# A change to a kernel

A Trainium2 kernel in raw Bass. Each change is traced through the code before it is run; then its result is given, and at the end why.

## The inputs

From the reference program:

~~~python
D_MODEL = 1024
BATCH = 1
SEQ = 256
DEPTH = 1
MIX_WIDTH = D_MODEL
HYENA_WIDTH = MIX_WIDTH // 2
HYENA_ORDER = 2
HYENA_GROUPS = 8
SHORT_CONV_WIDTH = 3
FILTER_EMB_DIM = 33
FILTER_BANDS = (FILTER_EMB_DIM - 1) // 2
FILTER_HIDDEN = 64
DECAY_TARGET = 1e-2
FAST_DECAY_PCT = 0.3
SLOW_DECAY_PCT = 1.5
ATTN_WIDTH = MIX_WIDTH - HYENA_WIDTH
ATTN_HEADS = 4
ATTN_HEAD_DIM = ATTN_WIDTH // (2 * ATTN_HEADS)
Q_BLOCK = 128
HYENA_COLS = (HYENA_ORDER + 1) * HYENA_WIDTH
IN_COLS = HYENA_COLS + 3 * ATTN_WIDTH
N_EXPERTS = 16
EC_CAPACITY_FACTOR = 2
EXPERT_FF = 2816
NORM_EPS = 1e-6
DEPTH_2 = 2
D_FF = 2816
PLE_DIM = 256
CONV_WIDTH = 3
CONV_CH = 512
S5_CH = 512
S5_GROUP = 16
S5_GROUPS = S5_CH // S5_GROUP
S5_STATE = 64
AB_IN = 3 * CONV_CH + S5_CH
N_HEADS = 8
HEAD_DIM = 128
N_KV_HEADS = 2
IDX_HEADS = 8
IDX_DIM = 64
TOPK_MAX = 256
C_SIZES = (N_HEADS * HEAD_DIM, N_KV_HEADS * HEAD_DIM, N_KV_HEADS * HEAD_DIM,
           IDX_HEADS * IDX_DIM, IDX_DIM, IDX_HEADS)
def setup_inputs(seed=0):
    out = dict(first_inputs(seed))
    for name, value in second_inputs(seed + 1).items():
        if name != "x":
            out[name + "_2"] = value
    return out
def setup_inputs(seed=0):
    import zlib
    import numpy as np
    out = dict(_drawn_inputs(seed))
    spreads = {}
    factors = {'filt_freq': 2.883,
     'hyena_norm_g': 3.883,
     'lambda_k1': 3.225,
     'lambda_k2': 2.883,
     'subln_g': 4.519,
     'ffn_norm_g': 4.702,
     'final_norm_g': 8.278,
     's5_lam_re_2': 64.0,
     's5_lam_im_2': 64.0,
     's5_log_dt_2': 64.0,
     's5_b_re_2': 64.0,
     's5_b_im_2': 64.0,
     's5_c_re_2': 64.0,
     's5_c_im_2': 64.0,
     's5_b_glu_2': 64.0,
     's5_w_glu_2': 2.764}
    for name, (base, spread) in spreads.items():
        noise = np.random.default_rng([zlib.crc32(name.encode()), seed]).standard_normal(out[name].shape)
        drawn = base * np.exp(spread * noise) if base else spread * noise
        out[name] = jnp.asarray(drawn.astype(out[name].dtype))
    for name, factor in factors.items():
        out[name] = (out[name] * factor).astype(out[name].dtype)
    return out
~~~

## The kernel

This version passes the check below. Parts that the changes do not touch are left out, as marked.

~~~python
import math
from contextlib import ExitStack
import numpy as np
import concourse.bass as bass
from concourse import mybir
F32 = mybir.dt.float32
F32R = mybir.dt.float32r
I32 = mybir.dt.int32
ALU = mybir.AluOpType
ACT = mybir.ActivationFunctionType
AX = mybir.AxisListType.X
P = 128
S = 256
ST = S // P
D = 1024
DK = D // P
EPS = 1e-6
HY = 512
HC = HY // P
NORD = 2
NF = 2 * S
FM = NF // P
EMB, HID = 33, 64
HEADS, DH = 4, 64
# ... lines 25 to 41 left out
QH, HD, KVH, IH, ID = 8, 128, 2, 8, 64
# ... lines 43 to 74 left out
class InOrder:
# ... lines 76 to 78 left out
        self.engine = engine
        return self
    def __call__(self, instruction):
        self.count += 1
        instruction.then_inc(self.done, 1)
        self.engine.wait_ge(self.done, self.count)
# ... lines 85 to 87 left out
        self.last = [-1] * WIDE
# ... lines 89 to 102 left out
        self.last[s] = n
# ... lines 104 to 122 left out
def meet(k, name, engine, i):
    engine.drain().then_inc(k.passed[name], 1)
    for other in ENGINES:
        if other != name:
            engine.wait_ge(k.passed[other], i + 1)
# ... lines 128 to 149 left out
    k.ps = stack.enter_context(nc.psum_tensor("ps", [P, 8, 512], F32))
# ... lines 151 to 155 left out
    def sem(name):
        if name not in made:
            made[name] = stack.enter_context(nc.semaphore(name))
        return made[name]
    k.sem = sem
# ... lines 161 to 167 left out
    k.hT = k.arena[:, HT0:HT0 + DK * S].rearrange("p (k s) -> p k s", k=DK)
    k.ident = fix(k, "ident")
# ... lines 170 to 179 left out
def area(core, at, width, /, **shape):
    return view(core.arena[:, R0 + at:R0 + at + width], **shape)
# ... lines 182 to 188 left out
def load_slots(k, sync, weights):
    for n, pairs in weights:
        if k.use.freed[n]:
            sync.wait_ge(k.slot_freed, k.use.freed[n])
        for dst, src in pairs:
            sync.dma_start(dst, src).then_inc(k.ready(n), 16)
# ... lines 195 to 201 left out
    step(vector.scalar_tensor_tensor(out=out, in0=n, scalar=-c1, in1=angle, op0=ALU.mult, op1=ALU.add))
    step(vector.scalar_tensor_tensor(out=out, in0=n, scalar=-c2, in1=out, op0=ALU.mult, op1=ALU.add))
    step(vector.scalar_tensor_tensor(out=out, in0=n, scalar=-c3, in1=out, op0=ALU.mult, op1=ALU.add))
# ... lines 205 to 246 left out
    b.sq = view(five(2048, 1024), n=2)
# ... lines 248 to 258 left out
def prologue(k, t, first_out):
    sem = k.sem
# ... lines 261 to 263 left out
    square_sum, root, normed = sem("ms_ready"), sem("ms_root"), sem("normed")
# ... lines 265 to 271 left out
    hy_square = sem("hy_square")
# ... lines 273 to 278 left out
    sq_put, ms_done, at_root, at_inverse = sem("sq_put"), sem("ms_done"), sem("at_root"), sem("at_inverse")
# ... lines 280 to 294 left out
    scale = DH ** -0.5
# ... lines 296 to 305 left out
    def load(sync):
        sync.dma_start(k.x, t["x"].rearrange("b (t p) d -> p (b t) d", p=P)).then_inc(x_loaded, 16)
        for dst, src in ((b.z_sb[0:EMB, :], t["zT"]), (b.w1[0:EMB, :], t["filt_w1"][0]), (b.w2[0:HID, :], t["filt_w2"][0])):
            sync.dma_start(dst, src).then_inc(small_loaded, 16)
        sync.dma_start(k.arena[:, 0:LOADED], t["fixed"]).then_inc(fixed_loaded, 16)
        sync.dma_start(k.wr, t["w_router"][0].rearrange("(k p) e -> p k e", p=P)).then_inc(sem("router_loaded"), 16)
        sync.dma_start(fix(k, "rates"), t["s5_rates"]).then_inc(sem("s5_rates_loaded"), 16)
        for n in range(DK - 2):
            sync.dma_start(slot(k, n), t["w_in_tiles"][n]).then_inc(k.ready(n), 16)
            if n == 0:
                sync.dma_start(b.w3[0:HID, :], t["filt_w3"][0]).then_inc(taps_loaded, 16)
# ... lines 317 to 324 left out
    def tensor(pe):
# ... lines 326 to 366 left out
        def frequency(i):
# ... lines 368 to 373 left out
            cols, src = (slice(mm * P, (mm + 1) * P), (b.plus if mm < 2 else b.minus)) if mm < FM else (slice(S, S + 1), b.plus)
# ... lines 375 to 378 left out
        def turn_z(o):
            if o:
                pe.wait_ge(gated, HC)
# ... lines 382 to 399 left out
        def wave_rest(o, c):
# ... lines 401 to 403 left out
            if c >= 2:
                pe.wait_ge(gated, HC * o + c - 1)
# ... lines 406 to 416 left out
        def turn(h):
# ... lines 418 to 489 left out
        for n in range(2):
            pe.wait_ge(sq_put, n + 1)
# ... lines 492 to 502 left out
        for c in range(HC):
            pe.wait_ge(hy_square, c + 1)
# ... lines 505 to 511 left out
        pe.wait_ge(gated, 2 * HC)
# ... lines 513 to 520 left out
        pe.wait_ge(mix_put, 2 + HC)
    def scalar(act):
        def high(c):
            if c % 3 == 0:
                act.wait_ge(k.ready(c // 3), 16)
            act.activation(k.w_high[:, c % HIGHS], raw(c), ACT.Copy).then_inc(win_high, 1)
        def put(c):
            act.wait_ge(column_done, c + 1)
            if c < 12:
                act.activation(b.u[:, c, :], k.ps[:, c % 3, 0:S], ACT.Identity, scale=conv_w[:, 12 + c:13 + c],
                               bias=conv_b[:, c:c + 1]).then_inc(centre_put, 1)
            else:
                act.wait_ge(freq_ready, FREQS)
                act.activation(b.qk[:, c - 12, :], k.ps[:, c % 3, 0:S], ACT.Copy).then_inc(copied, 1)
        def put_values(i):
            act.wait_ge(column_done, COLUMNS + 1 + i)
            act.activation(b.v[:, i, :], k.ps[:, 6 + i, :], ACT.Copy).then_inc(copied, 1)
# ... lines 538 to 545 left out
        def put_z(o):
            for ti in range(ST):
                act.wait_ge(z_turned, ST * o + ti + 1)
                act.activation(b.zs[:, ti, :], k.ps[:, ti, :], ACT.Copy).then_inc(z_put, 1)
        def skipped(o, c):
            act.wait_ge(gated, HC * (o - 1) + c + 1) if o else act.wait_ge(convolved, 8 + c + 1)
            act.activation(b.zsk[:, c, :], z[:, c, :], ACT.Copy,
                           scale=fix(k, "skip")[:, 4 * o + c:4 * o + c + 1]).then_inc(skip_put, 1)
        def frequency(i):
# ... lines 555 to 559 left out
            if mm < FM:
                if mm == 0:
                    act.activation(b.Kn[:, order, :], filter_bank(i), ACT.Copy)
                act.activation(b.K[:, order, mm, :], filter_bank(i), ACT.Copy).then_inc(freq_put, 1)
            else:
                act.wait_ge(freq_put, i)
                act.activation(b.Kn[0:1, order, :], filter_bank(i)[0:1, :], ACT.Copy).then_inc(freq_put, 1)
        def exponentials(h):
            act.wait_ge(score_put, h + 1)
            for n in range(4):
                act.activation(b.s[:, h % 2, n, :], b.s[:, h % 2, n, :], ACT.Exp, scale=-1.0,
                               bias=m[:, 8 + 4 * (h % 2) + n:9 + 4 * (h % 2) + n],
                               accum_out=m[:, 16 + 4 * (h % 2) + n:17 + 4 * (h % 2) + n]).then_inc(exp_done, 1)
        def turned(h):
            act.wait_ge(a_turned, h + 1)
            act.activation(b.aT[:, h % 2], k.ps[:, 6, :].rearrange("p (t s) -> p t s", t=ST), ACT.Copy).then_inc(aT_put, 1)
        def output(h):
            act.wait_ge(o_done, h + 1)
            act.activation(b.oT[:, h, :], k.ps[:, 7, 0:S], ACT.Copy).then_inc(o_put, 1)
        def square(c):
            act.wait_ge(gated, HC + c + 1)
            act.activation(b.tmp[:, c, :], z[:, c, :], ACT.Square).then_inc(hy_square, 1)
# ... lines 582 to 584 left out
        for i, kk in enumerate(KK_ORDER):
# ... lines 586 to 588 left out
            act.activation(k.hT_high[:, kk, :], x_bank(kk), ACT.Copy, scale=fix(k, "attn_g")[:, kk:kk + 1]).then_inc(hT_high, 1)
# ... lines 590 to 614 left out
        for c in range(HC):
# ... lines 616 to 620 left out
        for c in range(HC):
# ... lines 622 to 628 left out
        for n in range(2):
            act.wait_ge(o_put, HEADS)
            act.activation(b.sq[:, n, :], b.oT[:, 2 * n:2 * n + 2, :], ACT.Square).then_inc(sq_put, 1)
# ... lines 632 to 634 left out
        act.activation(at_rms, k.ps[:, 6, 0:8], ACT.Sqrt, scale=1.0 / P, bias=eps).then_inc(at_root, 1)
# ... lines 636 to 638 left out
        act.activation(b.hy_m, k.ps[:, 5, 0:4 * HC], ACT.Sqrt, bias=eps).then_inc(at_root, 1)
    def vector(dve):
        step = k.vector_order.on(dve)
# ... lines 642 to 683 left out
        def gate(o, c):
            if c == 0:
                dve.wait_ge(gated, HC * o)
            dve.wait_ge(wave_done, HC * o + c + 1)
            dve.wait_ge(skip_put, HC * o + c + 1)
# ... lines 689 to 691 left out
        def score(h):
# ... lines 693 to 695 left out
            for c in range(2):
                dve.wait_ge(score_done, 2 * h + c + 1)
                for ti in range(ST):
                    n = ST * c + ti
                    last = dve.tensor_tensor_reduce(b.s[:, h % 2, n, :], k.ps[:, SCORE_BANKS[h][c], ti * S:(ti + 1) * S],
                                                    b.bias[:, h, ti, :], -scale, 3e38, ALU.add, ALU.min,
# ... lines 702 to 721 left out
        dve.tensor_scalar(stat[:, 2:4], stat[:, 0:2], 1.0 / D, EPS, ALU.mult, ALU.add).then_inc(square_sum, 1)
# ... lines 723 to 728 left out
        for i, kk in enumerate(KK_ORDER):
# ... lines 730 to 738 left out
        for c in range(COLUMNS):
# ... lines 740 to 746 left out
            if c == 8:
                dve.wait_ge(l1_done, ST * 4)
                step(dve.reciprocal(b.inv, k.ps[:, 6, 0:NORD * HC]))
# ... lines 750 to 768 left out
        for c in range(HC):
# ... lines 770 to 783 left out
        for n in range(2):
            dve.wait_ge(inverse_turned, n + 1)
            dve.scalar_tensor_tensor(out=mixT[:, HC + 2 * n:HC + 2 * n + 2, :], in0=b.oT[:, 2 * n:2 * n + 2, :],
# ... lines 787 to 790 left out
        dve.tensor_copy(b.inverse.rearrange("p c (g d) -> p (c g) d", g=2),
                        b.hy_m.unsqueeze(2).to_broadcast([P, 4 * HC, P // 2])).then_inc(at_inverse, 1)
        for c in range(HC):
# ... lines 794 to 797 left out
    def gpsimd(pool):
# ... lines 799 to 807 left out
        for h in range(HEADS):
            pool.tensor_scalar(b.bias[:, h], b.dist, -slopes[h] / scale, None, ALU.mult).then_inc(bias_put, 1)
        for o in range(NORD):
            first, second = b.prods
            pool.wait_ge(product_put, 8 * o + 2)
            if o:
                pool.wait_ge(wave_done, HC * o)
# ... lines 815 to 820 left out
def mixer_part(k, pe, first, t, chunks, done=None):
    for half in range(2):
        for kk in chunks:
            w = slot(k, first + kk // 3)[:, (kk % 3) * D + half * 512:(kk % 3) * D + (half + 1) * 512]
            last = pe.matmul(k.ps[:, 2 * t + half, :], k.hT[:, kk, t * P:(t + 1) * P], w, start=(kk == HC),
                             stop=(kk == HC - 1), skip_group_check=True)
        if done:
            last.then_inc(done, 1)
def mixer_out(k, first, mixT, seed=None, put=None):
    out_done = k.sem("out_done")
    def tensor(pe):
        for n in range(first, first + 3):
            pe.wait_ge(k.ready(n), k.use.mark[n])
        for t in range(ST):
            for half in range(2):
                for kk in range(DK):
                    if put and (t, half) == (0, 0):
                        pe.wait_ge(put[0], put[1] + kk + 1)
                    w = slot(k, first + kk // 3)[:, (kk % 3) * D + half * 512:(kk % 3) * D + (half + 1) * 512]
# ... lines 840 to 844 left out
def routing(k, first_out):
    sem = k.sem
    out_done = sem("out_done")
    ms_ready, rt_root, r_ready, normed = sem("ms_ready"), sem("ms_root"), sem("rt_h_ready"), sem("normed")
# ... lines 849 to 872 left out
    def gather(pe, kk):
# ... lines 874 to 878 left out
        for t in range(ST):
            for part in range(2):
                last = pe.matmul(k.ps[:, 4 + kk % 4, :], h_parts[part][:, t, kk * P:(kk + 1) * P], pick[:, t, :],
                                 start=(t == 0 and part == 0), stop=(t == ST - 1 and part == 1))
        last.then_inc(xin_done, 1)
    def turn_weights(pe):
        pe.wait_ge(weight_ready, 2)
        pe.wait_ge(xin_put, DK)
        for q in range(NG):
            for t in range(ST):
                last = pe.transpose(k.ps[:, 7 - q // 2, (q % 2) * S + t * P:(q % 2) * S + (t + 1) * P],
                                    pickw[:, t, q * P:(q + 1) * P], k.ident)
# ... lines 891 to 898 left out
    def tensor(pe):
        for t in range(ST):
            mixer_part(k, pe, first_out, t, range(HC), out_done)
        pe.drain().then_inc(k.slot_freed, 3)
        for t in range(ST):
            pe.wait_ge(normed, 2 + t + 1)
            for half in range(2):
                for j in range(4):
                    kk = 4 * half + j
                    last = pe.transpose(k.ps[:, 4 + 2 * t + half, j * P:(j + 1) * P], k.x[:, t, kk * P:(kk + 1) * P], k.ident)
                last.then_inc(hT_bank, 1)
        pe.wait_ge(aff_ready, 1)
        for t in range(ST):
            for kk in range(DK):
                pe.wait_ge(xT_put, 2 * t + kk // 4 + 1)
                last = pe.matmul(k.ps[0:NE, 0, t * P:(t + 1) * P], wr[:, kk, :], k.hT[:, kk, t * P:(t + 1) * P],
                                 start=(kk == 0), stop=(kk == DK - 1))
        last.then_inc(logits_done, 1)
        pe.wait_ge(aff_ready, 2)
# ... lines 918 to 928 stand in the diff
        last.then_inc(slots_turned, 1)
        keep_busy(k, pe, 7, 1)
    def scalar(act):
        def put_turned(t):
            for half in range(2):
                act.wait_ge(hT_bank, 4 + 2 * t + half + 1)
                act.activation(k.hT[:, 4 * half:4 * half + 4, t * P:(t + 1) * P],
                               k.ps[:, 4 + 2 * t + half, :].rearrange("p (k s) -> p k s", k=4), ACT.Copy).then_inc(xT_put, 1)
        def scaled(t):
            act.activation(h[:, t, :], k.x[:, t, :], ACT.Copy, scale=m[:, 4 + t:5 + t]).then_inc(r_ready, 1)
            act.activation(h_parts[0][:, t, :], k.x[:, t, :], ACT.Copy, scale=m[:, 4 + t:5 + t]).then_inc(h_high, 1)
        put_turned(0)
        act.wait_ge(ms_ready, 2)
# ... lines 942 to 946 left out
        for t in range(ST):
            act.activation(aff[:, t, :], logit[:, t, :], ACT.Exp, bias=m[:, 6 + t:7 + t],
                           accum_out=m[:, 8 + t:9 + t]).then_inc(aff_exp, 1)
        scaled(1)
        for kk in range(DK):
            act.wait_ge(xin_done, kk + 1)
            act.activation(k.xin[:, kk, :], k.ps[:, 4 + kk % 4, :], ACT.Copy,
                           scale=fix(k, "ffn_g")[:, kk:kk + 1]).then_inc(xin_put, 1)
    def vector(dve):
        step = k.vector_order.on(dve)
# ... lines 957 to 959 left out
        for t in range(ST):
            for half in range(2):
                dve.wait_ge(out_done, 2 * t + half + 1)
                part = k.x[:, t, half * 512:(half + 1) * 512]
                last = dve.tensor_tensor(part, part, k.ps[:, 2 * t + half, :], ALU.add)
# ... lines 965 to 971 left out
        dve.tensor_scalar(m[:, 2:4], m[:, 0:2], 1.0 / D, EPS, ALU.mult, ALU.add).then_inc(ms_ready, 1)
# ... lines 973 to 1010 left out
            pool.tensor_tensor(h_parts[1][:, t, :], h[:, t, :], h_parts[0][:, t, :].bitcast(F32), ALU.subtract).then_inc(h_split, 1)
    return Stage(tensor, scalar, vector, gpsimd)
def experts(k, base, w_gate, w_up, w_down, final_norm_g, rates):
    nc = k.nc
    sem = k.sem
    x_ready, gate_up_done, silu_put, hidden_put = sem("ex_x_ready"), sem("gate_up_done"), sem("silu_put"), sem("hidden_put")
    turned, hidT_put, hidT_rest_put, down_done, y_put = sem("ex_turned"), sem("hidT_put"), sem("hidT_rest_put"), sem("down_done"), sem("y_put")
    xe = area(k, 6144, 256, k=DK)
# ... lines 1019 to 1025 stand in the diff
    mark = [k.use.landing(base + n) for n in range(per)]
    again = [k.use.landing(base + per + n) - mark[n] for n in range(per)]
    for e in range(2, NE):
        for n in range(per):
            k.use.landing(base + per * e + n)
    def load(sync):
        def expert(e):
            for n in range(per):
                s = slot(k, base + n)
                ready = k.ready(base + n)
                if isinstance(e, int) and n < WIDE:
# ... lines 1037 to 1041 left out
                    else:
                        sync.wait_ge(mix_put, 2 + HC)
                else:
                    sync.wait_ge(k.slot_freed, e * per + (base + n - WIDE + 1))
                if n < 2 * DK:
                    w, kk = (w_gate, w_up)[n % 2], n // 2
                    sync.dma_start(s[:, 0:FF], w[0, bass.ds(e, 1), kk * P:(kk + 1) * P, :].rearrange("e p f -> p (e f)")).then_inc(ready, 16)
                else:
                    first, tiles = DOWN_SLOTS[n - 2 * DK]
                    sync.dma_start(s[:, 0:tiles * D], w_down[bass.ds(e, 1), first * P * D:(first + tiles) * P * D]
# ... lines 1052 to 1059 left out
    def tensor(pe):
        pe.sem_inc(gate_up_done, 1)
        def expert(e, last_one=False, first_one=False):
# ... lines 1063 to 1067 left out
            if last_one:
                pe.wait_ge(y_put, NE)
                for n, bank in enumerate(EARLY_BANKS):
                    weighted_sum(k, pe, range(NG - 1), n // 2, n % 2, bank).then_inc(sem("sum_done"), 1)
# ... lines 1072 to 1091 left out
            for m in range(FT + 1):
                w = P if m < FT else FR
                last = pe.transpose(k.ps[0:w, 4 + m // 4, (m % 4) * P:(m % 4 + 1) * P], hidden[:, m * P:m * P + w], k.ident)
                if m == 0:
                    last.then_inc(k.slot_freed, 1)
            last = pe.transpose(k.ps[:, 5, 2 * P:3 * P], hidden[:, FG - P:FG], k.ident)
# ... lines 1098 to 1101 left out
            for n, (first, tiles) in enumerate(DOWN_SLOTS, 2 * DK):
                pe.wait_ge(k.ready(base + n), e * again[n] + mark[n])
                for i in range(first, first + tiles):
                    g, m = DOWN_TILES[i]
                    for j in range(NG):
                        last = pe.matmul(k.ps[32 * j:32 * j + CAP, 6, 0:256], hidT[:, m, 32 * g:32 * g + CAP],
                                         slot(k, base + n)[:, (i - first) * D + j * 256:(i - first) * D + (j + 1) * 256],
                                         start=(i == 0), stop=(i == len(DOWN_TILES) - 1))
                if n < per - 1:
                    last.then_inc(k.slot_freed, 1)
            last.then_inc(down_done, 1)
            pe.drain().then_inc(k.slot_freed, 1)
        expert(0, first_one=True)
        with pe.Fori(1, NE - 1) as e:
            expert(e)
# ... lines 1117 to 1123 stand in the diff
            for half in range(2):
                act.activation(silu[:, half * FH:(half + 1) * FH], k.ps[:, half, 0:FH], ACT.Silu).then_inc(silu_put, 1)
            act.wait_ge(turned, e + 1)
            act.activation(hidT[:, 0:4, :], k.ps[:, 4, :], ACT.Copy).then_inc(hidT_put, 1)
    def vector(dve):
        dve.sem_inc(y_put, 1)
        rates.vector(dve)
        k.put_weights(dve)
# ... lines 1132 to 1151 left out
        step = k.vector_order.on(dve)
        for n, bank in enumerate(EARLY_BANKS):
            dve.wait_ge(sem("sum_done"), n + 1)
            part = k.x[:, n // 2, (n % 2) * 512:(n % 2 + 1) * 512]
            step(dve.tensor_tensor(part, part, k.ps[:, bank, :], ALU.add))
# ... lines 1157 to 1159 left out
def keep_busy(k, pe, bank, count):
    for _ in range(count):
        pe.matmul(k.ps[:, bank, 0:256], k.ident, k.arena[:, 0:256], start=True, stop=True)
def weighted_sum(k, pe, parts, t, half, bank):
    for q in parts:
        last = pe.matmul(k.ps[:, bank, :], k.weightT[:, q, t * P:(t + 1) * P], k.Y[:, q, half * 512:(half + 1) * 512],
                         start=(q == parts[0]), stop=(q == parts[-1]))
    return last
class Turn:
    def __init__(self, k):
        self.k, self.x_put, self.bank = k, k.sem("x_put"), k.sem("x_turned")
    def tensor(self, pe):
        k = self.k
        pe.wait_ge(self.x_put, 2 * ST)
# ... lines 1174 to 1196 stand in the diff
        pe.wait_ge(y_put, NE + 1)
        for t in range(ST):
            for half in range(2):
                weighted_sum(k, pe, [NG - 1], t, half, 2 * t + half).then_inc(sum_done, 1)
        keep_busy(k, pe, 7, 7)
        turn.tensor(pe)
# ... lines 1203 to 1208 stand in the diff
    def vector(dve):
        step = k.vector_order.on(dve)
        for t in range(ST):
# ... lines 1212 to 1228 stand in the diff
    def __init__(self, k, sums_done, sums_before, factor, bank=4, ahead=0, seed=None, behind=None):
        sem = k.sem
        self.bank, self.ahead = bank, ahead
        self.spare = (7, 0) if bank == 4 else (7, 7)
        self.k, self.sums_done, self.sums_before, self.factor = k, sums_done, sums_before, factor
        self.seed, self.behind, self.hT_put = seed, behind, sem("hT_put")
        if seed is not None:
            k.hT_puts += 1
# ... lines 1237 to 1245 left out
    def tensor(self, pe):
        k = self.k
        keep_busy(k, pe, self.spare[0], self.ahead)
        for t in range(ST):
            if t:
                keep_busy(k, pe, self.spare[0], 3)
            for half in range(2):
                pe.wait_ge(self.normed[t], 2 * self.u + half + 1)
                for j in range(4):
                    kk = 4 * half + j
                    last = pe.transpose(k.ps[:, self.bank + 2 * t + half, j * P:(j + 1) * P], k.x[:, t, kk * P:(kk + 1) * P], k.ident)
# ... lines 1257 to 1259 left out
        elif self.seed is None:
            keep_busy(k, pe, self.spare[1], 3)
# ... lines 1262 to 1264 left out
    def copy(self, engine, write, banks):
        k = self.k
        for t, half in banks:
            engine.wait_ge(self.turned, 2 * ST * self.u + 2 * t + half + 1)
            for j in range(4):
                kk = 4 * half + j
                g, b = (fix(k, n)[:, DK * self.u + kk:DK * self.u + kk + 1] for n in ("ln_g", "ln_b"))
                last = write(k.hT[:, kk, t * P:(t + 1) * P], k.ps[:, self.bank + 2 * t + half, j * P:(j + 1) * P], g, b)
        return last
    def scalar(self, act):
        k = self.k
        for t in range(ST):
            act.wait_ge(self.var_ready, ST * self.u + t + 1)
            act.activation(self.of(t, 14), self.of(t, 14), ACT.Sqrt).then_inc(self.root, 1)
            if t == 0:
                act.wait_ge(self.ab_ready, self.u + 1)
                for half in range(2):
                    act.activation(k.x[:, 0, half * 512:(half + 1) * 512], k.ps[:, half, :], ACT.Identity,
                                   scale=self.of(0, 15), bias=self.of(0, 16)).then_inc(self.normed[0], 1)
        write = lambda out, src, g, b: act.activation(out, src, ACT.Identity, scale=g, bias=b)
        last = self.copy(act, write, [(0, 0), (0, 1)])
        if self.seed is not None:
            last.then_inc(self.hT_put, 1)
        self.copy(act, write, [(1, 0)])
    def vector(self, dve):
        k = self.k
        step = k.vector_order.on(dve)
# ... lines 1292 to 1297 left out
        def scale(t):
# ... lines 1299 to 1305 left out
        scale(0).then_inc(self.ab_ready, 1)
        statistics(1, 1)
        variance(1)
        step(scale(1))
        for half in range(2):
            dve.tensor_scalar(k.x[:, 1, half * 512:(half + 1) * 512], k.ps[:, 2 + half, :], self.of(1, 15), self.of(1, 16),
                              ALU.mult, ALU.add).then_inc(self.normed[1], 1)
        self.copy(dve, lambda out, src, g, b: dve.tensor_scalar(out, src, g, b, ALU.mult, ALU.add), [(1, 1)])
def residual(k, pe, seed, tiles=range(ST)):
    for t in tiles:
        for kk in range(DK):
            pe.matmul(k.ps[:, 2 * t + kk // 4, (kk % 4) * P:(kk % 4 + 1) * P], k.hT[:, kk, t * P:(t + 1) * P], seed,
# ... lines 1318 to 1325 left out
def ffn(k, u, base, slots=SLOTS, beside=None, project=None):
    sem = k.sem
# ... lines 1328 to 1338 left out
    before = FC * u
# ... lines 1340 to 1345 left out
    def raw(c, w):
        return slot(k, base + c)[:, w * D:(w + 1) * D].rearrange("p (k f) -> p k f", k=DK)
    def tensor(pe):
# ... lines 1349 to 1361 left out
        def down(c, e=0):
# ... lines 1363 to 1365 left out
            def part(t, half, i, j):
                return pe.matmul(k.ps[:, 2 * t + half, :], k.hidsplit[:, b, i, t * P:(t + 1) * P],
                                 k.w2[:, b, j, half * 512:(half + 1) * 512], start=False, stop=False, skip_group_check=True)
            if c < FC - 1:
                for t in range(ST):
                    for i, j in ((0, 0), (0, 1), (1, 0)):
                        for half in range(2):
                            last = part(t, half, i, j)
            else:
                for t in range(ST):
                    for half in range(2):
                        for i, j in ((0, 0), (0, 1), (1, 0)):
                            last = part(t, half, i, j)
# ... lines 1379 to 1394 left out
    def pair_high(act, c, w, e=0):
        if w == 0:
            act.wait_ge(k.ready(base + c), landed(c, e))
        act.activation(k.w13[:, c % 2, w, 0], raw(c, w), ACT.Copy).then_inc(w13_high, 1)
    def pair_low(engine, c, w, e=0):
        engine.wait_ge(w13_high, e * (2 * UNROLL) + (high_before + 2 * c + w + 1))
        engine.tensor_tensor(k.w13[:, c % 2, w, 1], raw(c, w), k.w13[:, c % 2, w, 0].bitcast(F32),
# ... lines 1402 to 1409 left out
    def scalar(act):
        def down_high(c, e=0):
            if c:
                act.wait_ge(k.slot_freed, e * UNROLL + (base + c - 1))
            act.activation(k.w2[:, c % 2, 0], slot(k, base + c)[:, 2 * D:3 * D], ACT.Copy).then_inc(w2_high, 1)
        def chunk(c, e=0):
            for w in range(2):
                act.wait_ge(pair_done, e * (2 * UNROLL) + (2 * (before + c) + w + 1))
                act.activation(sums[:, w, :], k.ps[:, bank(c, w), S:2 * S], ACT.Copy).then_inc(rest_put, 1)
# ... lines 1419 to 1423 left out
            act.activation(k.hidsplit[:, c % 2, 0], hidden[:, c % 2, :], ACT.Copy).then_inc(hidden_high, 1)
# ... lines 1425 to 1430 left out
        for kk in range(DK):
            act.activation(k.hsplit[:, 0, kk, :], k.hT[:, kk, :], ACT.Copy).then_inc(h_high, 1)
# ... lines 1433 to 1441 left out
    def vector(dve):
        def down_low(c, e=0):
            dve.wait_ge(w2_high, e * UNROLL + (before + c + 1))
            dve.tensor_tensor(k.w2[:, c % 2, 1], slot(k, base + c)[:, 2 * D:3 * D], k.w2[:, c % 2, 0].bitcast(F32),
# ... lines 1446 to 1462 left out
        for kk in range(DK):
            dve.wait_ge(h_high, h_before + kk + 1)
            dve.tensor_tensor(k.hsplit[:, 1, kk, :], k.hT[:, kk, :], k.hsplit[:, 0, kk, :].bitcast(F32),
# ... lines 1466 to 1501 left out
        step, sm = self.k.vector_order.on(dve), self.sm
# ... lines 1503 to 1509 left out
        step(dve.scalar_tensor_tensor(out=sm(5), in0=sm(4), scalar=-1.0, in1=sm(4), op0=ALU.mult, op1=ALU.max))
# ... lines 1511 to 1532 left out
    return area(k, 3072, 2048, n=4)
# ... lines 1534 to 1542 left out
        step, sm = k.pool_order.on(pool), s5_small(k)
# ... lines 1544 to 1592 left out
def conv_s5(k, base):
    sem = k.sem
# ... lines 1595 to 1686 left out
        for kk in range(2):
# ... lines 1688 to 1699 left out
        for kk in range(2, 4):
# ... lines 1701 to 1711 left out
    def scalar(act):
        def copied(i):
            act.wait_ge(q["column_done"], B["column_done"] + i + 1)
            out = u[:, i, :] if i < 4 else gates[:, (i - 4) // 3, (i - 4) % 3, :]
            act.activation(out, column_bank(i), ACT.Copy).then_inc(q["copied"], 1)
        for n in range(4):
            act.wait_ge(q["bc_turned"], n + 1)
            act.activation((bT if n < 2 else cT)[:, n % 2], k.ps[:, n, :].rearrange("p (q c) -> p q c", q=4),
                           ACT.Copy).then_inc(q["bc_put"], 1)
# ... lines 1721 to 1732 left out
    def vector(dve):
        step = k.vector_order.on(dve)
# ... lines 1735 to 1752 left out
        def scan(j):
            c, sn = phases(j)
            part = prods[j % 4]
            for n in range(2):
                dve.wait_ge(q["v_put"], 2 * j + n + 1)
                for i in range(2):
                    tile = 2 * j + i
                    dve.tensor_tensor_scan(part[:, 2 * n, i, :], mag[:, tile:tile + 1].to_broadcast([P, S]),
                                           part[:, 2 * n, i, :], 0.0, ALU.mult, ALU.add).then_inc(q["w_put"], 1)
            dve.wait_ge(q["w_put"], 4 * j + 4)
            dve.tensor_tensor(part[:, 1], part[:, 0], c, ALU.mult).then_inc(q["s_put_dve"], 1)
# ... lines 1764 to 1784 left out
    def gpsimd(pool):
        def add(j):
            part = prods[j % 4]
            pool.wait_ge(q["v_parts"], 4 * j + 4)
            pool.tensor_tensor(part[:, 0], part[:, 0], part[:, 1], ALU.add).then_inc(q["v_put"], 1)
            pool.tensor_tensor(part[:, 2], part[:, 2], part[:, 3], ALU.subtract).then_inc(q["v_put"], 1)
        add(0)
        for j in range(8):
# ... lines 1793 to 1795 left out
            part = prods[j % 4]
            for n, phase in enumerate((sn, c)):
                pool.wait_ge(q["s_put_dve"], 2 * j + n + 1)
                pool.tensor_tensor(part[:, 2 * n], part[:, 2 * n], phase, ALU.mult).then_inc(q["s_put"], 1)
# ... lines 1800 to 1808 left out
        for half in range(2):
# ... lines 1810 to 1815 left out
def ple(k, u, base, project, out=None):
    sem = k.sem
    proj_done, gate_done, sig_put, part_put, turned, x_put, stored = (
        sem(f"ple_{s}") for s in ("proj_done", "gate_done", "sig_put", "part_put", "turned", "x_put", "stored"))
    before = 2 * ST * u
# ... lines 1821 to 1827 left out
    def tensor(pe):
        project(pe, 1)
        for kk in range(DK):
# ... lines 1831 to 1842 left out
        for i in range(4):
# ... lines 1844 to 1847 left out
            for j in range(4):
                kk = 4 * half + j
                src = sig[:, i, j * P:(j + 1) * P] if out is None else k.hT[:, kk, t * P:(t + 1) * P]
# ... lines 1851 to 1853 left out
        if out is None:
            pe.wait_ge(x_put, before + 2)
            residual(k, pe, fix(k, "seed2"), (0,))
    def scalar(act):
        for kk in range(DK):
            act.activation(k.hsplit[:, 0, kk, :], k.hT[:, kk, :], ACT.Copy).then_inc(h_high, 1)
            if kk % 3 == 0:
                act.wait_ge(k.ready(base + kk // 3), k.use.mark[base + kk // 3])
            act.activation(w_parts(kk)[0], raw(kk), ACT.Copy).then_inc(w_high, 1)
# ... lines 1863 to 1868 left out
        if out is not None:
            for i in range(4):
                t, cols = i // 2, slice((i % 2) * 512, (i % 2 + 1) * 512)
                act.wait_ge(x_put, before + i + 1)
                act.dma_start(out[0, t * P:(t + 1) * P, cols], k.x[:, t, cols]).then_inc(stored, 16)
            act.wait_ge(stored, 16 * 4)
    def vector(dve):
        for kk in range(DK):
# ... lines 1877 to 1885 left out
        for i in range(4):
            t, half = i // 2, i % 2
            dve.wait_ge(turned, before + i + 1)
            if out is None:
                x = k.hT[:, 4 * half:4 * half + 4, t * P:(t + 1) * P]
                dve.tensor_tensor(x, x, k.ps[:, i, :].rearrange("p (k s) -> p k s", k=4), ALU.add).then_inc(x_put, 1)
            else:
                dve.wait_ge(part_put, before + i + 1)
                dve.tensor_tensor(k.x[:, t, half * 512:(half + 1) * 512], sig[:, i, :], k.ps[:, i, :],
                                  ALU.add).then_inc(x_put, 1)
# ... lines 1896 to 1900 left out
def sparse_attention(k, base, causal, positions):
    sem = k.sem
# ... lines 1903 to 1940 left out
    scale = HD ** -0.5
# ... lines 1942 to 1956 left out
    def split_low(engine, n, half):
        engine.wait_ge(w_high, high_before + 2 * (n - 1) + half + 1)
        return engine.tensor_tensor(w_part(n, 1)[:, rows(half)], by_chunk(slot(k, base + n), n)[:, rows(half)],
                                    w_part(n, 0)[:, rows(half)].bitcast(F32), ALU.subtract)
    def rope(engine, step, buffers, c0, heads, width, a0, half):
        part = pr[:, :, c0:c0 + heads * width].rearrange("p t (h d) -> p t h d", d=width)
# ... lines 1963 to 1976 left out
    def tensor(pe):
# ... lines 1978 to 1995 left out
        def turn_index(kk):
# ... lines 1997 to 1999 left out
            for i, (_, at) in enumerate(INDEX):
                for t in range(ST):
                    src = ki2[:, t, :] if at is None else pr[:, t, at:at + P]
# ... lines 2003 to 2034 left out
        def turn(h):
# ... lines 2036 to 2069 left out
        keep_busy(k, pe, 3, 7)
# ... lines 2071 to 2074 left out
        keep_busy(k, pe, 3, 1)
        pe.wait_ge(q["turned_put"], INDEX_TURNS + 5)
        for h in range(QH + 3):
            if 1 <= h < QH - 1:
                scores(h + 1)
            if h == 2:
                keep_busy(k, pe, 3, 3)
            if 2 <= h < QH + 2:
                turn(h - 2)
# ... lines 2084 to 2091 left out
    def scalar(act):
        def high(n):
            act.wait_ge(k.ready(base + n), k.use.mark[base + n])
            for half in range(2):
                act.activation(w_part(n, 0)[:, rows(half)], by_chunk(slot(k, base + n), n)[:, rows(half)],
                               ACT.Copy).then_inc(w_high, 1)
        PLACES = ((0, W + ID, pr, WIDE, 1.0), (W + ID, W + ID + IH, wi, 0, IH ** -0.5 * ID ** -0.5),
                  (584, 840, pr, QH * HD, 1.0), (840, 1096, v, 0, 1.0), (1096, C_IN, pr, 0, 1.0))
        def copies(n):
            for t in range(ST):
                act.wait_ge(q["column_done"], B["column_done"] + 2 * n + t + 1)
                for c0, c1, to, at, factor in PLACES:
                    a0, a1 = max(c0, C_FIRST[n]), min(c1, C_FIRST[n] + C_WIDTH[n])
                    if a0 < a1:
                        last = act.activation(to[:, t, at + a0 - c0:at + a1 - c0],
                                              k.ps[:, 2 * (n % 2) + t, a0 - C_FIRST[n]:a1 - C_FIRST[n]], ACT.Copy, scale=factor)
# ... lines 2108 to 2116 left out
        def pair_put(i):
            act.wait_ge(q["turned"], INDEX_TURNS + i + 1)
            for j, (to, _) in enumerate(PAIRS[i]):
                last = act.activation(to, k.ps[:, PAIR_BANK[i], j * S:(j + 1) * S], ACT.Copy)
            last.then_inc(q["turned_put"], 1)
        for kk in range(DK):
            act.activation(k.c_hT_high[:, kk, :], k.hT[:, kk, :], ACT.Copy).then_inc(h_high, 1)
# ... lines 2124 to 2133 left out
        for b in range(INDEX_TURNS):
            act.wait_ge(q["turned"], b + 1)
            for i in range(2 * b, min(2 * b + 2, len(INDEX))):
                last = act.activation(INDEX[i][0], k.ps[:, 4 + b, (i % 2) * S:(i % 2 + 1) * S], ACT.Copy)
# ... lines 2138 to 2152 left out
        def exponentials(h):
            act.wait_ge(q["score_put"], B["score_put"] + h + 1)
            for t in range(ST):
                act.activation(s[:, h % 4, t, :], s[:, h % 4, t, :], ACT.Exp, scale=-1.0, bias=neg(h)[:, t:t + 1],
                               accum_out=total(h)[:, t:t + 1]).then_inc(q["exp_done"], 1)
        def output(h):
            act.wait_ge(q["o_done"], B["o_done"] + h + 1)
            act.activation(mixT[:, h, :], k.ps[:, 4 + h % 2, 0:S], ACT.Copy).then_inc(q["o_put"], 1)
# ... lines 2161 to 2167 left out
    def vector(dve):
        step = k.vector_order.on(dve)
        def lows(n, half):
            split_low(dve, n, half).then_inc(w_split, 1)
        for kk in range(DK):
            dve.wait_ge(h_high, h_before + kk + 1)
            dve.tensor_tensor(k.c_hT_low[:, kk, :], k.hT[:, kk, :], k.c_hT_high[:, kk, :].bitcast(F32),
# ... lines 2175 to 2182 left out
        step(dve.scalar_tensor_tensor(out=arg[:, 1], in0=arg[:, 0], scalar=-1.0, in1=arg[:, 0], op0=ALU.mult, op1=ALU.max))
# ... lines 2184 to 2203 left out
        for t in range(ST):
            w = slice(0, P * (t + 1))
            for r in range(TOPK // 8):
                src = left[:, t, w] if r else score[:, t, w]
                step(dve.max(m[:, 8:16], src))
                step(dve.match_replace(out=left[:, t, w], in_to_replace=m[:, 8:16], in_values=src, imm_value=TAKEN))
# ... lines 2210 to 2217 left out
        def weights(h):
# ... lines 2219 to 2221 left out
            for t in range(ST):
                dve.tensor_tensor_reduce(s[:, h % 4, t, :], k.ps[:, h % 2, t * S:(t + 1) * S], keep[:, t, :], -scale, 3e38,
# ... lines 2224 to 2243 left out
        step = k.pool_order.on(pool)
# ... lines 2245 to 2247 left out
        for half in range(2):
# ... lines 2249 to 2263 left out
        step = k.pool_order.on(pool)
        pool.wait_ge(k.ready(base), k.use.mark[base])
        for half in range(2):
# ... lines 2267 to 2271 left out
def second(k, t, base, out):
# ... lines 2273 to 2280 left out
    def add_ple(i, n, project, out=None):
        new = weights_in_slots(k, n, t["ple_w_gate_2"][i], 3, D)
        k.use.landing(n + 3, 2)
        new += [(n + 3, [(slot(k, n + 3, 2 * D), t["ple_proj"][i]), (slot(k, n + 3)[:, 2 * D:2 * D + 2 * S], t["pT"][i])])]
# ... lines 2285 to 2291 left out
    new += weights_in_slots(k, n + S5_SLOTS, t["ab_w_out_2"][0], 3, D)
# ... lines 2293 to 2302 left out
    new += weights_in_slots(k, n + C_SLOTS, t["c_w_out_2"][0], 3, D)
# ... lines 2304 to 2308 left out
def laid_out_second(a):
# ... lines 2310 to 2317 left out
    columns = np.asarray(a["ab_w_in_2"][0]).reshape(DK, P, 16, P)[:, :, S5_ORDER].transpose(2, 1, 0, 3).reshape(16, P, D)
    glu = np.asarray(a["s5_w_glu_2"][0]).reshape(4, P, CC).transpose(1, 0, 2).reshape(P, 4 * CC)
    s5_slots = [np.concatenate(columns[3 * i:3 * i + 3], 1) for i in range(5)] + [np.concatenate([columns[15], glu], 1)]
    w1, w3 = (np.asarray(a[n]).reshape(4, DK, P, FC, P).transpose(0, 3, 2, 1, 4).reshape(4, FC, P, D)
              for n in ("ffn_w1_2", "ffn_w3_2"))
    w2 = np.asarray(a["ffn_w2_2"]).reshape(4, FC, P, D)
# ... lines 2324 to 2328 left out
    return {
# ... lines 2330 to 2337 left out
        "ple_proj": np.ascontiguousarray(np.asarray(a["ple_w_proj_2"]).reshape(2, PLE // P, P, D).transpose(0, 2, 1, 3)
                                         .reshape(2, P, 2 * D)),
# ... lines 2340 to 2352 left out
def program(nc, t, out):
    with ExitStack() as stack:
# ... lines 2355 to 2358 left out
        loads = weights_in_slots(k, n_out, t["w_out"][0], 3, D)
        stages = []
        route = routing(k, n_out)
        expert_loads, expert_stage = experts(k, n_experts, t["w_gate"], t["w_up"], t["w_down"],
                                             t["final_norm_g"], Rates(k))
# ... lines 2364 to 2393 left out
def constants():
# ... lines 2395 to 2418 left out
    return {
# ... lines 2420 to 2422 left out
        "ident": eye, "ones": np.ones((P, P), f32), "ones0": ones0,
# ... lines 2424 to 2430 left out
def laid_out(a):
    c = constants()
    def by_channel(v):
        v = np.asarray(v)
        return np.ascontiguousarray(v.reshape(-1, P).T)
# ... lines 2436 to 2439 left out
    parts.update(attn_g=by_channel(a["attn_norm_g"]), conv_w=by_channel(a["conv_w"]), conv_b=by_channel(a["conv_b"]),
                 skip=by_channel(a["hyena_skip"]), hy_g=by_channel(a["hyena_norm_g"]), subln_g=by_channel(a["subln_g"]),
                 ffn_g=by_channel(a["ffn_norm_g"]), filt=filt, conv_w2=by_channel(a["conv_w_2"]),
                 s5_d=by_channel(a["s5_d_2"]), b_glu=by_channel(a["s5_b_glu_2"]),
                 ln_g=by_channel(a["ln_g_2"]), ln_b=by_channel(a["ln_b_2"]))
    out = {n: np.ascontiguousarray(a[n]) for n in WHOLE}
    out["fixed"] = np.concatenate([parts[n] for n, (at, w) in FIX.items() if at < LOADED], 1)
    out["w_in_tiles"] = np.ascontiguousarray(np.asarray(a["w_in"][0]).reshape(DK, P, DK, 3, P).transpose(2, 1, 3, 0, 4)
                                             .reshape(DK, P, 3 * D))
    for n in ("dft", "filt_tables", "zT", "dist"):
        out[n] = c[n]
    lam = np.concatenate([a[n][0] for n in ("lambda_q1", "lambda_k1", "lambda_q2", "lambda_k2")])
    down = np.asarray(a["w_down"][0]).reshape(NE, NG, FG, D)
# ... lines 2453 to 2462 stand in the diff
    import concourse.bacc as bacc
    from concourse.bass_utils import run_bass_kernel_spmd
    arrays = laid_out({n: np.asarray(v) for n, v in inputs.items()})
    nc = bacc.Bacc("TRN2", target_bir_lowering=False, num_devices=1)
    tensors = {n: nc.dram_tensor(f"in_{n}", v.shape, mybir.dt.from_np(v.dtype), kind="ExternalInput").ap()
               for n, v in arrays.items()}
    out = nc.dram_tensor("result", (1, S, D), F32, kind="ExternalOutput").ap()
    program(nc, tensors, {"out": out})
    done = run_bass_kernel_spmd(nc, [{f"in_{n}": v for n, v in arrays.items()}], core_ids=[0])
    return done.results[0]["result"]
~~~

## The check

Each version is built for the chip and then run in the instruction-level simulator with its race detector on. The run must end, and the outputs must be finite and agree with the reference within bounds. A version can fail by a data race, a semaphore race, a deadlock, NaN or inf, wrong values, a read of memory that it has not written, or a refusal by the build. The simulator fills memory that was never written with NaN and refuses most reads of bytes that still belong to an earlier tile.

## Change 1, to the kernel above

~~~diff
--- before.py
+++ after.py
@@ -918,11 +918,12 @@
         for t in range(ST):
             last = pe.transpose(k.ps[:, 1, t * NE:(t + 1) * NE], logitT[0:NE, t * P:(t + 1) * P], k.ident[0:NE, 0:NE])
         last.then_inc(aff_turned, 1)
+        keep_busy(k, pe, 7, 5)
         pe.wait_ge(aff_ready, 3)
         for t in range(ST):
             last = pe.transpose(k.ps[0:NE, 2, t * P:(t + 1) * P], aff[:, t, :], k.ident)
         last.then_inc(aff_turned, 1)
-        keep_busy(k, pe, 7, 5)
+        keep_busy(k, pe, 7, 12)
         pe.wait_ge(slots_ready, 1)
         for t in range(ST):
             last = pe.transpose(k.ps[:, 3, t * NE:(t + 1) * NE], count[0:NE, t * P:(t + 1) * P], k.ident[0:NE, 0:NE])
@@ -1019,7 +1020,8 @@
     silu = area(k, 6400, FG)
     hidden = area(k, 6400 + FG, FG)
     hidT = area(k, 6400 + 2 * FG, (FT + 1) * P, m=FT + 1)
-    k.final_g = area(k, 9600, D)
+    k.final_g = area(k, 9600, DK)
+    k.by_rms = area(k, 8192, ST * P, t=ST)
     k.Y = area(k, 2048, NG * D, q=NG)
     mix_put = sem("mix_put")
     per = 3 * DK
@@ -1117,7 +1119,7 @@
         expert(NE - 1, last_one=True)
     def scalar(act):
         act.wait_ge(sem("weight_ready"), 2)
-        act.dma_start(k.final_g, final_norm_g.partition_broadcast(P)).then_inc(sem("g_loaded"), 16)
+        act.dma_start(k.final_g, final_norm_g).then_inc(sem("g_loaded"), 16)
         rates.scalar(act)
         with act.Fori(0, NE) as e:
             act.wait_ge(gate_up_done, e + 2)
@@ -1174,23 +1176,27 @@
         for b in range(4):
             for j in range(4):
                 kk, t = 2 * b + j // 2, j % 2
-                last = pe.transpose(k.ps[:, 4 + b, j * P:(j + 1) * P], k.x[:, t, kk * P:(kk + 1) * P], k.ident)
+                last = pe.matmul(k.ps[:, 4 + b, j * P:(j + 1) * P], k.x[:, t, kk * P:(kk + 1) * P], k.by_rms[:, t, :],
+                                 start=True, stop=True)
             last.then_inc(self.bank, 1)
     def copy(self, engine, write, banks):
         k = self.k
+        engine.wait_ge(k.sem("g_loaded"), 16)
         for b in banks:
             engine.wait_ge(self.bank, b + 1)
-            write(k.hT[:, 2 * b:2 * b + 2, :], k.ps[:, 4 + b, :].rearrange("p (k s) -> p k s", k=2))
+            for i in range(2):
+                kk = 2 * b + i
+                write(k.hT[:, kk, :], k.ps[:, 4 + b, i * S:(i + 1) * S], k.final_g[:, kk:kk + 1])
     def scalar(self, act):
-        self.copy(act, lambda out, src: act.activation(out, src, ACT.Copy), (1, 3))
+        self.copy(act, lambda out, src, g: act.activation(out, src, ACT.Copy, scale=g), (1, 3))
     def vector(self, dve):
-        self.copy(dve, lambda out, src: dve.tensor_copy(out, src), (0, 2))
+        self.copy(dve, lambda out, src, g: dve.tensor_scalar(out, src, g, None, ALU.mult), (0, 2))
 def experts_combine(k):
     sem = k.sem
-    g_loaded, sum_done = sem("g_loaded"), sem("sum_done")
+    sum_done, x_summed, squared = sem("sum_done"), sem("hy_square"), sem("sq_put")
+    summed_before, squared_before = HC, 2
     ms_ready, root, y_put = sem("ms_ready"), sem("ms_root"), sem("y_put")
-    g = k.final_g
-    sq = area(k, 7168, 1024)
+    sq, act_sq = area(k, 7168, 1024), area(k, 6144, 1024)
     m = misc(k, 10, 30)
     turn = Turn(k)
     def tensor(pe):
@@ -1203,6 +1209,8 @@
     def scalar(act):
         act.wait_ge(sem("down_done"), NE)
         k.begin[0].scalar(act)
+        act.wait_ge(x_summed, summed_before + 2)
+        act.activation(act_sq, k.x[:, 0, :], ACT.Square, accum_out=m[:, 0:1]).then_inc(squared, 1)
         act.wait_ge(ms_ready, 3)
         act.activation(m[:, 2:4], m[:, 2:4], ACT.Sqrt).then_inc(root, 1)
         turn.scalar(act)
@@ -1212,17 +1220,18 @@
             for half in range(2):
                 dve.wait_ge(sum_done, 4 + 2 * t + half + 1)
                 part = k.x[:, t, half * 512:(half + 1) * 512]
-                step(dve.tensor_tensor(part, part, k.ps[:, 2 * t + half, :], ALU.add))
-            step(dve.tensor_tensor_reduce(sq, k.x[:, t, :], k.x[:, t, :], 1.0, 0.0, ALU.mult, ALU.add, m[:, t:t + 1]))
+                dve.tensor_tensor(part, part, k.ps[:, 2 * t + half, :], ALU.add).then_inc(x_summed, 1)
+        dve.wait_ge(x_summed, summed_before + 2 * ST)
+        step(dve.tensor_tensor_reduce(sq, k.x[:, 1, :], k.x[:, 1, :], 1.0, 0.0, ALU.mult, ALU.add, m[:, 1:2]))
+        dve.wait_ge(squared, squared_before + 1)
         dve.tensor_scalar(m[:, 2:4], m[:, 0:2], 1.0 / D, EPS, ALU.mult, ALU.add).then_inc(ms_ready, 1)
         dve.wait_ge(root, 3)
         step(dve.reciprocal(m[:, 4:6], m[:, 2:4]))
-        dve.wait_ge(g_loaded, 16)
         for t in range(ST):
-            dve.scalar_tensor_tensor(out=k.x[:, t, :], in0=k.x[:, t, :], scalar=m[:, 4 + t:5 + t], in1=g,
-                                     op0=ALU.mult, op1=ALU.mult).then_inc(turn.x_put, 2)
+            dve.tensor_scalar(k.by_rms[:, t, :], k.ident, m[:, 4 + t:5 + t], None, ALU.mult).then_inc(turn.x_put, 2)
         turn.vector(dve)
     def gpsimd(pool):
+        pool.wait_ge(ms_ready, 3)
         k.begin[0].gpsimd(pool)
     return Stage(tensor, scalar, vector, gpsimd)
 class NormAndTurn:
@@ -2453,10 +2462,11 @@
     tiles = [down[:, g, m * P:(m + 1) * P] if m < FT else np.concatenate([down[:, g, FT * P:], down[:, g + 1, FT * P:]], 1)
              for g, m in DOWN_TILES]
     out["w_down"] = np.concatenate([np.stack(tiles[first:first + n], 2).reshape(NE, -1) for first, n in DOWN_SLOTS], 1)
+    out["final_norm_g"] = by_channel(a["final_norm_g"])
     out["lam_rows"] = np.ascontiguousarray(np.broadcast_to(lam, (P, lam.size)))
     out.update(laid_out_second(a))
     return out
-WHOLE = ["x", "filt_w1", "filt_w2", "filt_w3", "w_out", "w_router", "w_gate", "w_up", "final_norm_g",
+WHOLE = ["x", "filt_w1", "filt_w2", "filt_w3", "w_out", "w_router", "w_gate", "w_up",
          "ple_w_gate_2",
          "ab_w_out_2", "c_w_out_2"]
 def kernel(**inputs):
~~~

### Trace

**Step 1, the hunks.**
- Routing: `keep_busy(k, pe, 7, 5)` moves ahead of the `aff_ready` 3 wait, and 12 more follow the second transpose group; bank 7, columns 0:256.
- Experts, buffers: `k.final_g` shrinks from 1024 to 8 words at 9600; `k.by_rms` is new, 256 words at 8192.
- Experts, scalar: the DMA takes `final_norm_g` without a broadcast.
- Turn: transposes become matmuls against `k.by_rms`; copies multiply by `k.final_g[:, kk]` and wait on `g_loaded`.
- Combine: `hy_square` and `sq_put` are reused with bases 4 and 2; `act_sq` is at 6144; Act squares x tile 0, DVE tile 1; pool waits `ms_ready` 3.
- Host: `final_norm_g` goes through `by_channel` and leaves `WHOLE`.

**Step 2, routing fillers.** Could bank 7 still be read by Act when the five early fillers write it? Its last reader is `put_turned(1)`, half 1, which raises `xT_put` to 4. PE passes `pe.wait_ge(xT_put, 2 * t + kk // 4 + 1)` with t=1, kk=4, value 4, before the last four logits matmuls, and the fillers follow those. The next bank 7 use, `gather` with kk=3, is also by PE. The fillers read `k.ident` and `k.arena[:, 0:256]`, as existing ones do. None of them waits or increments, so counts stay. Closed by the `xT_put` wait.

**Step 3, space of the new buffers.** NG is 4 (four 256-wide column groups of D), FG = 2816/4 = 704, FT = 5, FR = 64. `xe` is 6144..6400, `silu` 6400..7104, `hidden` 7104..7808, `hidT` 7808..8576, `k.Y` 2048..6144. So `act_sq` 6144..7168 covers `xe`, `silu` and part of `hidden`, and `by_rms` 8192..8448 lies inside `hidT`. `sq` 7168..8192 meets neither.

Is PE finished with `hidT` before DVE writes `by_rms`? The last down matmuls precede `down_done`; PE passes `pe.wait_ge(y_put, NE + 1)` before the final sums. Their `sum_done` values 5 to 8 are awaited by DVE before its adds. MATMULs complete in program order, by the Trainium skill's TensorE page, so `sum_done` also covers earlier reads of `hidT`, `hidden` and `xe`. Act's write `hidT_put` is consumed by PE before the down matmuls (their wait lines are left out, unchanged). DVE's own `silu` reads precede its adds. Act writes `act_sq` only after `x_summed` 6, raised by those adds. The order is a chain.

**Step 4, could begin[0] write those regions?** `k.begin[0].scalar` and `.gpsimd` are not printed. If they hold the `pair_high`/`pair_low` work, one weight's high and low parts are 2048 contiguous words; such a span cannot fit in 6144..7168 without meeting `sq` or `k.Y`, nor between 8192 and 9600 without meeting the old `final_g`. The actual place of `k.w13` is left out; nothing printed contradicts disjointness.

**Step 5, semaphore bases.** `hy_square`: `square(c)` increments once per c and PE waits to HC = 4, so the base is 4. New increments: t=0 gives 5, 6; t=1 gives 7, 8. Act waits 4+2 = 6, both halves of tile 0; DVE waits 4+4 = 8. Can an unrelated increment meet the wait? The four old ones come from Act in the prologue, and PE has waited for all of them. `sq_put`: the prologue loop over n in range(2) gives 2, PE waits 2; the combine gives 3, and DVE waits 2+1 = 3. `ms_ready`: one in the prologue (`square_sum`), one in routing, whose Act waits 2; the combine gives 3. Each base agrees.

**Step 6, the DVE adds without `step`.** Do two consecutive adds depend on each other? Each touches its own half of its own tile and its own bank 2t+half; the early sums on the same halves were issued with `step`. The reduce reads tile 1 after `dve.wait_ge(x_summed, summed_before + 2 * ST)`, a true completion wait. `m[:, 1:2]` is then covered by `step`, `m[:, 0:1]` by `squared` 3, before `tensor_scalar(m[:, 2:4], ...)`. The reciprocal goes through `step` before `by_rms` uses m as scalar. No stale read remains.

**Step 7, does the pool wait close a cycle?** Pool now waits for `ms_ready` 3, which needs DVE, which needs Act's square, which follows `k.begin[0].scalar(act)`. A cycle would need Act's begin to wait on pool. The printed `pair_high` waits only on `k.ready`; `down_high` waits on `slot_freed` only for c > 0, a PE count. The body of begin is left out, but nothing printed in these helpers waits on pool's output. PE's final sums wait on `y_put`, from DVE. No cycle is visible.

**Step 8, the turn.** `x_put`: two increments of 2 give 4, and PE waits 2*ST = 4. The matmul yields out[d, s] = sum over p of x[p, d] * ident[p, s] * r[s] = x[s, d] * r[s], which is the scaled transpose, in fp32. With b=1: kk = 2, 2, 3, 3 and t = 0, 1, 0, 1, so columns 0:256 are kk=2 and 256:512 kk=3; the copy takes `i * S:(i + 1) * S` with kk = 2b+i. For b=3 the last is kk=7. Does `start=True` four times in one bank damage earlier columns? The skill's PSUM page says `first_mm` clears bits, not data, and nothing accumulates here. Each bank's count is raised by its last matmul. Act reads banks 5 and 7, DVE 4 and 6, so no bank is shared by the two.

**Step 9, final_g.** `by_channel` gives (128, 8) with [p, kk] = v[kk*128+p], matching hT's partition d and chunk kk. The DMA shapes are [128, 8] on both sides. Both copying engines wait `g_loaded` 16, the full increment. ACT `Copy` with a pointer scale occurs in `put_turned`'s neighbours, and DVE `tensor_scalar` reading PSUM with a [P,1] scalar is a legal single tensor input. Removal from `WHOLE` is offset by the assignment to `out`.

**Step 10, the unscaled x.** `k.x` no longer holds the normed value. Is it read later as such? `residual` and `ple` with `out is None` use `k.hT`; `NormAndTurn` writes `k.x` from PSUM before transposing it. Act's overwrite of tile 0 follows its own read and PE's, since the banks were awaited in `copy`. Values carry through hT only.

**Step 11, weighing.** No fault was found. The riskiest access is `by_rms` inside live `hidT`, closed by `dve.wait_ge(sum_done, 4 + 2 * t + half + 1)`. The residual risk is the unprinted begin stage, either as a cycle or as an overlap. The forecast is that the version will pass.

Verdict before the run: it passes the check (chance of passing: 87 in 100).

### Result

The version passed the check. It also gave the right result on a Trainium2 chip.

## Why change 1 passed

A near version failed with a data race:

~~~text
RaceCondition: Single-core race (core 0)
WRITE(arena_50) without proper synchronization with prior op READ(arena_50) which is PE instruction #4454, but this WRITE is only synchronized with PE instructions through #4452.
Prior Instruction I-2385 :  PE Matmult out=[dt.float32@ps_set+1536:[[4096, 128], [1, 512]]] in=[dt.float32@arena_50_set+11096:[[16256, 128], [1, 512]], dt.float32@arena_50_set+14936:[[16256, 128], [1, 128]]] start_tensor_calc=True stop_tensor_calc=True tile_size=(128, 128) tile_position=(0, 0)  update:S[sum_done]++1
[cut]
~~~

From that version to this one:

~~~diff
--- before.py
+++ after.py
@@ -1197,5 +1197,5 @@
     summed_before, squared_before = HC, 2
     ms_ready, root, y_put = sem("ms_ready"), sem("ms_root"), sem("y_put")
-    sq, act_sq = area(k, 7168, 1024), area(k, 8576, 1024)
+    sq, act_sq = area(k, 7168, 1024), area(k, 6144, 1024)
     m = misc(k, 10, 30)
     turn = Turn(k)
~~~

The tight spot is `act_sq`, which Act writes once tile 0 is summed, while PE may still be summing tile 1. `act.wait_ge(x_summed, summed_before + 2)` (value 6) covers only the two tile 0 sums. The kept line is `sq, act_sq = area(k, 7168, 1024), area(k, 6144, 1024)`: the words of `act_sq`, 6144 to 7168, hold `xe`, `silu` and part of `hidden`, whose readers finish before those sums.

The near version put it at 8576. The message gives the reader as the matmul to `ps` word 1536, bank 3, so t=1, half=1, with `update:S[sum_done]++1`. Its moving operand, arena word 11096, is `k.Y` at 2048+3·1024+512 = 5632, so `R0` is 5464. Its other operand, 14936, then lies at area word 9472: `k.weightT[:, 3, 128:256]`, words 9472 to 9600, inside 8576 to 9600. The WRITE is cut off, so Act's `Square` is the likely writer, as the one-line fix indicates. It was synchronized through #4452, likely the tile 0, half 1 sum, and not with #4454.

The rule, from the message: a write must be ordered after an earlier operation's read of the same bytes. In the passing version the write avoids `weightT` altogether.

The trace in hindsight. Step 3 decided it: it puts `act_sq` on 6144 to 7168 and closes the earlier readers through the sums awaited before `x_summed` 6. It never placed `weightT`, which the last sums still read, so step 11 names `by_rms` as riskiest although DVE writes that only after all four sums; the near miss lay in `act_sq`, ordered after two. The message puts the `weightT` operand at area words 9472 to 9600, clear of both.

Steps 4 and 7 rested on the unprinted `begin` stage, step 4 also on a guess about the layout of `k.w13`. The simulator pass found no race or cycle there, and the chip run gave the right result.

To carry over. When scratch is written after only part of a group of matmuls has been awaited, place every operand the remaining matmuls still read, weights included, and check the scratch words against each.
